# A change to a kernel

A Trainium2 kernel in Tile. Each change is traced through the code before it is run; then its result is given, and at the end why.

## The inputs

From the reference program:

~~~python
D_MODEL = 1024
BATCH = 1
SEQ = 256
DEPTH = 2
HEAD_DIM = 64
HY_WIDTH = D_MODEL // 2
HY_ORDER = 2
HY_FILT_HIDDEN = 64
HY_POS_BANDS = 16
HY_EMB = 1 + 2 * HY_POS_BANDS
HY_FAST_DECAY_PCT = 0.3
HY_SLOW_DECAY_PCT = 1.5
HY_DECAY_TARGET = 1e-2
WINDOWS = (128, 512, 2048)
DILATIONS = (1, 4, 16)
N_GROUPS = 3
HEADS_PER_GROUP = 4
N_ATT_HEADS = N_GROUPS * HEADS_PER_GROUP
ATT_WIDTH = N_ATT_HEADS * HEAD_DIM
ATT_OUT = HEADS_PER_GROUP * HEAD_DIM
REL_BUCKETS = 32
REL_MAX_DISTANCE = 1024
D_FF = (8 * D_MODEL // 3) // 128 * 128
N_BRANCH = 2
IN_WIDTH = 3 * HY_WIDTH + 3 * ATT_WIDTH
EPS = 1e-6
NEG = -1e30
kernel_name = "hybrid_hyena_dilated_attn_macaron"
_first_inputs = setup_inputs
_narrow_inputs = setup_inputs
~~~

The reference program's inputs, by name, type and shape:

~~~text
x: float32 [1, 256, 1024]
rel_bias: float32 [32, 12]
ffn1_norm: float32 [2, 1024]
ffn1_w_gate: float32 [2, 1024, 2688]
ffn1_w_up: float32 [2, 1024, 2688]
ffn1_w_down: float32 [2, 2688, 1024]
mix_norm: float32 [2, 1024]
w_in: float32 [2, 1024, 3840]
w_gate: float32 [2, 1024, 2048]
b_gate: float32 [2, 2048]
hy_conv_w: float32 [2, 3, 1536]
hy_conv_b: float32 [2, 1536]
hy_filt_w1: float32 [2, 33, 64]
hy_filt_b1: float32 [2, 64]
hy_filt_w2: float32 [2, 64, 64]
hy_filt_b2: float32 [2, 64]
hy_filt_w3: float32 [2, 64, 2048]
hy_skip: float32 [2, 2, 512]
q_norm: float32 [2, 64]
k_norm: float32 [2, 64]
w_hy_proj: float32 [2, 512, 1024]
w_at_proj: float32 [2, 256, 1024]
w_out: float32 [2, 1024, 1024]
ffn2_norm: float32 [2, 1024]
ffn2_w_gate: float32 [2, 1024, 2688]
ffn2_w_up: float32 [2, 1024, 2688]
ffn2_w_down: float32 [2, 2688, 1024]
~~~

## The kernel

This version passes the check below. Parts that the changes do not touch are left out, as marked.

~~~python
import math
from contextlib import ExitStack
import numpy as np
import concourse.bass as bass
import concourse.tile as tile
from concourse import mybir
from concourse._compat import with_exitstack
F32 = mybir.dt.float32
F32R = mybir.dt.float32r
AF = mybir.ActivationFunctionType
ALU = mybir.AluOpType
P = 128
DM = 1024
S = 256
NL = 2
DFF = 2688
KD = DM // P
MF = DFF // P
HW = 512
HD = 64
NBK = 32
REL_MAX = 1024
EPS = 1e-6
NEG = -1e30
BIG = 3e38
MAGIC = 12582912.0
NRAW = 4
NPAIR = 7
FEAT1 = (2, 3)
FILL = (0, 1, 0, 1)
FEAT = (1, 2)
WARM = 14
ROOM = (1.2, 2.2, 2.5, 1.5, 1.5)
MARGIN = 0.0
UNIT = 2.6
DEFER = 4
LEAD = 1
FW3 = (9, 18)
@with_exitstack
def hybrid_trunk(ctx: ExitStack, tc: tile.TileContext, a: dict, out: bass.AP):
    nc = tc.nc
    PSUM = bass.MemoryType.PSUM
    act, dve, pool = nc.scalar.activation, nc.vector, nc.gpsimd
    owed = [0.0]
    def counted(f):
        def g(**kw):
            owed[0] += 0.07 + 1.04e-3 * math.prod(kw["out"].shape[1:])
            return f(**kw)
        return g
    TT, TS, STT = [counted(f) for f in (dve.tensor_tensor, dve.tensor_scalar, dve.scalar_tensor_tensor)]
    wp = ctx.enter_context(tc.tile_pool(name="wp", bufs=1))
    cp = ctx.enter_context(tc.tile_pool(name="cp", bufs=1))
    gbp = ctx.enter_context(tc.tile_pool(name="gbp", bufs=1))
    ps = ctx.enter_context(tc.tile_pool(name="ps", bufs=1, space=PSUM))
    dr = ctx.enter_context(tc.tile_pool(name="dr", bufs=1, space=bass.MemoryType.DRAM))
    cnt = [0]
    def nm(s):
        cnt[0] += 1
        return f"{s}_{cnt[0]}"
    def bank(tag):
        return ps.tile([P, 512], F32, tag=tag, bufs={"acc": 3, "x": 3, "s": 2}[tag], name=nm(tag))
    def f32(t):
        return t.bitcast(F32)
    def mm(o, l, r, start, stop):
        nc.tensor.matmul(o, l, r, start=start, stop=stop)
    def split(hi, lo, src):
        act(out=hi, in_=src, func=AF.Copy)
        TT(out=lo, in0=src, in1=f32(hi), op=ALU.subtract)
    def three(o, wh, wl, xh, xl, start, stop):
        mm(o, wh, xh, start, False)
        mm(o, wh, xl, False, False)
        mm(o, wl, xh, False, stop)
    def transpose4(b, src):
        for q, ap in enumerate(src):
            nc.tensor.transpose(b[:, q * P:(q + 1) * P], ap, ident)
    srcs = []
    for l in range(NL):
        def ffn_w(w):
            for i in range(4):
                srcs.append((a[f"gx{w}"][l, i], DM))
            for m in range(2, MF):
                for g in range(2):
                    srcs.append((a[f"gu{w}"][l, m - 2, g].rearrange("p k c -> p (k c)"), DM))
                if w == 1 and m in FW3:
                    o = FW3.index(m)
                    srcs.append((a["fw3"][l][:, o * DM:(o + 1) * DM], DM))
            for k in range(MF):
                srcs.append((a[f"dn{w}"][l, k * P:(k + 1) * P], DM))
# ... lines 89 to 105 left out
    def loads(depth=NRAW):
        while ptr["dma"] < min(len(srcs), ptr["lo"] + depth):
            v = ptr["dma"]
            src, n = srcs[v]
            raws[v] = wp.tile([P, DM], F32, tag="raw", bufs=NRAW, name=nm("raw"))
            nc.sync.dma_start(raws[v][:, :n], src)
            ptr["dma"] += 1
    def pump_hi():
        v = ptr["hi"]
        if v >= min(ptr["dma"], ptr["done"] + NPAIR):
            return False
        n = srcs[v][1]
        pairs[v] = [wp.tile([P, DM], F32R, tag=t, bufs=NPAIR, name=nm(t)) for t in ("whi", "wlo")]
        act(out=pairs[v][0][:, :n], in_=raws[v][:, :n], func=AF.Copy)
        ptr["hi"] += 1
        return True
    def pump_lo(lead=0):
        v = ptr["lo"]
        if v >= ptr["hi"] - lead:
            return False
        n = srcs[v][1]
        hi, lo = pairs[v]
        TT(out=lo[:, :n], in0=raws.pop(v)[:, :n], in1=f32(hi)[:, :n], op=ALU.subtract)
        ptr["lo"] += 1
        loads()
        return True
    def pump(n=99, lead=0):
        loads()
        while n > 0 and (pump_hi() | pump_lo(lead)):
            n -= 1
    def retire(evac=None, n=1):
        ptr["done"] += n
        loads()
        first = getattr(evac, "first", False)
        if not first:
            pump_hi()
        late = evac() if evac is not None else None
        if first:
            pump_hi()
        pump_lo(LEAD)
        if late is not None:
            late()
        pump(lead=LEAD)
    def use():
        v = ptr["use"]
        ptr["use"] += 1
        return v
    side, urgent, pend = [], [], []
    due = {}
    def step(g):
        c = next(g, "end")
        if c == "end":
            due.pop(g, None)
            return c
        if c:
            due[g] = owed[0]
        return bool(c)
    def tick(room):
        for g in list(urgent):
            if due.get(g, 0.0) <= MARGIN and step(g) == "end":
                urgent.remove(g)
        live = [g for g in side if due.get(g, 0.0) <= MARGIN]
        while live and owed[0] < room:
            for g in list(live):
                c = step(g)
                if c == "end":
                    side.remove(g)
                if c:
                    live.remove(g)
                if owed[0] >= room:
                    break
    def passed(t):
        owed[0] = max(0.0, owed[0] - t)
        for g in due:
            due[g] -= t
    def flush():
        if pend:
            done, evac = pend.pop()
            retire(evac, done)
    def slot(fn, w, done=1, evac=None, room=0.0):
        if pend and getattr(pend[0][1], "first", False):
            flush()
        if room:
            tick(room)
        flush()
        while ptr["lo"] <= w:
            pump_lo()
        fn(*pairs[w])
        passed(UNIT)
        pend.append((done, evac))
    def drain(g):
        while g in side:
            if next(g, "end") == "end":
                side.remove(g)
    x = cp.tile([P, 2, DM], F32, name="x")
    ident = cp.tile([P, P], F32, name="ident")
    gT = cp.tile([P, KD], F32, name="gT")
    junk = cp.tile([P, 1], F32, name="junk")
    mhalf = cp.tile([P, 16], F32, name="mhalf")
    hT = [cp.tile([P, KD, S], F32R, name=f"hT{i}") for i in range(2)]
    dft = [cp.tile([P, 8, P], F32R, name=f"dft{i}") for i in range(2)]
    spec = cp.tile([P, 2, 4, HW], F32, name="spec")
    bias = cp.tile([P, 4, 640], F32, name="bias")
    qkg = cp.tile([P, NL, 2], F32, name="qkg")
    cw = cp.tile([P, NL, 4, 12], F32, name="cw")
    bg = cp.tile([P, NL, 16], F32, name="bg")
    gbs = {}
    def load_gain(gain):
        gb = gbp.tile([P, DM], F32, tag="gb", name=nm("gb"))
        nc.sync.dma_start(gb, gain.rearrange("(o d) -> o d", o=1).to_broadcast([P, DM]))
        gbs["gb"] = gb
    nst = {}
    def squares(j, h, acc=None, coef=None):
        if h == 0:
            nst[j] = gbp.tile([P, 2], F32, tag="ss", bufs=2, name=nm("ss"))
        sl = slice(h * 512, (h + 1) * 512)
        if acc is not None:
            STT(out=x[:, j, sl], in0=acc, scalar=coef, in1=x[:, j, sl], op0=ALU.mult, op1=ALU.add)
        sq = gbp.tile([P, 512], F32, tag="sq", name=nm("sq"))
        act(out=sq, in_=x[:, j, sl], func=AF.Square, scale=1.0 / 32.0, accum_out=nst[j][:, h:h + 1])
    def normalize(j, mid=None):
        v = gbp.tile([P, 1], F32, tag="v", bufs=2, name=nm("v"))
        TS(out=v, in0=nst[j][:, 0:1], scalar1=nst[j][:, 1:2], scalar2=EPS, op0=ALU.add, op1=ALU.add)
        r = gbp.tile([P, 1], F32, tag="r", bufs=2, name=nm("r"))
        pool.tensor_tensor(out=r, in0=v, in1=mhalf[:, :1], op=ALU.pow)
        if mid is not None:
            mid()
        xn = gbp.tile([P, DM], F32, tag="xn", name=nm("xn"))
# ... lines 234 to 240 left out
    def features(j, h):
# ... lines 242 to 244 left out
        b = b.rearrange("p (q t) -> p q t", q=4)
        if "gb" not in gbs:
            gs = [gT[:, 4 * h + q:4 * h + q + 1] for q in range(4)]
            for q in range(4):
                act(out=hi[:, q], in_=b[:, q], func=AF.Copy, scale=gs[q])
            def late():
                for q in range(4):
                    STT(out=lo[:, q], in0=b[:, q], scalar=gs[q], in1=f32(hi)[:, q], op0=ALU.mult, op1=ALU.subtract)
            return late
        act(out=hi, in_=b, func=AF.Copy)
        return lambda: TT(out=lo, in0=b, in1=f32(hi), op=ALU.subtract)
    def wstat(o, sl):
        def fn(wh, wl):
            for k in range(KD):
                three(o[:, sl], wh[:, k * P:(k + 1) * P], wl[:, k * P:(k + 1) * P],
                      hT[0][:, k, :], hT[1][:, k, :], k == 0, k == KD - 1)
        return fn
    def xstat(acc, i, n, js=(0, 1), c0=0, late=False):
        kk = DM // n
        def fn(wh, wl):
            for j in js:
                terms = ((0, wh), (1, wh), (0, wl)) if late else ((0, wh), (0, wl), (1, wh))
                for t, (x_, w_) in enumerate(terms):
                    for k in range(kk):
                        g = i * kk + k
                        mm(acc[j][:, c0:c0 + n], hT[x_][:, g, j * P:(j + 1) * P], w_[:, k * n:(k + 1) * n],
                           t == 0 and g == 0, t == 2 and g == KD - 1)
        return fn
    def opening(acc, evac, n):
        us = [use() for _ in range(4)]
        per = n // P
        def part(i, j):
            g, k = divmod(i, per)
            return xstat({j: acc[j][g]}, k, n, (j,), g * n if acc[j][0] is acc[j][-1] else 0, j == 0 and i > 1)
        for i in range(4):
            while ptr["lo"] <= us[i]:
                pump(1)
            part(i, 0)(*pairs[us[i]])
            if i in FEAT1:
                features(1, i - FEAT1[0])()
            for _ in range(FILL[i]):
                pump(1)
        evac(0)
        for i in range(4):
            u = us[i]
            slot(part(u - us[0], 1), u, evac=(lambda: evac(1)) if i == 3 else None)
    def proj_out(nk, lhs, coef, gain):
        acc = [[bank("x"), bank("acc")], [bank("acc"), bank("acc")]]
        def prod(k, js, hs=(0, 1)):
            def fn(wh, wl):
                for j in js:
                    xh, xl = lhs(k, j)
                    for h in hs:
                        sl = slice(h * 512, (h + 1) * 512)
                        mm(acc[j][h], xh, wh[:, sl], k == 0, False)
                        mm(acc[j][h], xh, wl[:, sl], False, False)
                    for h in hs:
                        sl = slice(h * 512, (h + 1) * 512)
                        mm(acc[j][h], xl, wh[:, sl], False, k == nk - 1)
            return fn
        if gain is not None:
            load_gain(gain)
        us = [use(), use()]
        for j in range(2):
            for k in range(2):
                slot(prod(k, (j,)), us[k], done=j, room=ROOM[4] if j == k else 0.0)
        for k in range(2, nk - DEFER):
            slot(prod(k, (0, 1)), use(), room=ROOM[4])
        us = [use() for _ in range(DEFER)]
        def group(j, h, i):
            while ptr["lo"] <= us[i]:
                pump_lo()
            prod(nk - DEFER + i, (j,), (h,))(*pairs[us[i]])
        flush()
        pump()
        if gain is None:
            for j, h in ((0, 0), (0, 1), (1, 0), (1, 1)):
                for i in range(DEFER):
                    group(j, h, i)
                sl = slice(h * 512, (h + 1) * 512)
                STT(out=x[:, j, sl], in0=acc[j][h], scalar=coef, in1=x[:, j, sl], op0=ALU.mult, op1=ALU.add)
                nc.sync.dma_start(out[j][:, sl], x[:, j, sl])
            return
        for j, h in ((0, 0), (0, 1), (1, 0)):
            for i in range(DEFER):
                group(j, h, i)
            squares(j, h, acc[j][h], coef)
            if (j, h) == (0, 1):
                normalize(0)
        lo = []
        for i in range(DEFER):
            group(1, 1, i)
            if i in FEAT:
                lo.append(features(0, len(lo)))
            ptr["done"] += 1
        loads()
        lo[0]()
        squares(1, 1, acc[1][1], coef)
        lo[1]()
        pump_hi()
        normalize(1)
        pump_lo()
    def ffn(l, w, gain, chains=()):
        with tc.tile_pool(name=nm("ffn"), bufs=1, reuse_waits="tile") as fp:
            hid2 = [fp.tile([P, 2, S], F32R, name=nm("hid")) for i in range(2)]
            hid = [[hid2[i][:, m, :] if m < 2 else fp.tile([P, S], F32R, name=nm("hid")) for m in range(MF)]
                   for i in range(2)]
            t2 = fp.tile([P, 4, 256], F32, tag="t2", name=nm("t2"))
            def evac(m):
                def ev(pb):
                    def fn():
                        t = fp.tile([P, S], F32, tag="t", bufs=2, name=nm("t"))
                        act(out=t, in_=pb[:, :S], func=AF.Tanh, scale=0.5)
                        STT(out=t, in0=t, scalar=1.0, in1=pb[:, :S], op0=ALU.add, op1=ALU.mult)
                        TT(out=t, in0=t, in1=pb[:, S:], op=ALU.mult)
                        act(out=hid[0][m], in_=t, func=AF.Copy)
                        return lambda: TT(out=hid[1][m], in0=t, in1=f32(hid[0][m]), op=ALU.subtract)
                    return fn
                return ev
            gens = [c(fp) for c in chains]
            for g in gens:
                next(g)
            fstate.clear()
            sls = (slice(0, S), slice(S, 2 * S))
            acc = [[bank("acc")] * 2 for _ in range(2)]
            def first(j):
                t, g, u = t2[:, j, :], acc[j][0][:, :256], acc[j][1][:, 256:]
                act(out=t, in_=g, func=AF.Tanh, scale=0.5)
                STT(out=t, in0=t, scalar=1.0, in1=g, op0=ALU.add, op1=ALU.mult)
                TT(out=t, in0=t, in1=u, op=ALU.mult)
                if j == 1:
                    g = turn()
                    due[g] = owed[0]
                    urgent.append(g)
            def turn():
                b = bank("x")
                transpose4(b, [t2[:, j, q * P:(q + 1) * P] for q in range(2) for j in range(2)])
                split(*[t.rearrange("p q s -> p (q s)") for t in hid2], b)
                yield True
            opening(acc, first, 256)
            side.extend(gens)
            for m in range(2, MF):
                pb = bank("acc")
                slot(wstat(pb, sls[0]), use(), room=ROOM[3])
                slot(wstat(pb, sls[1]), use(), evac=evac(m)(pb), room=ROOM[3])
                if w == 1 and m in FW3:
                    fw3_unit(FW3.index(m))
            proj_out(MF, lambda k, j: (hid[0][k][:, j * P:(j + 1) * P], hid[1][k][:, j * P:(j + 1) * P]), 0.25, gain)
            flush()
            for g in gens:
                drain(g)
    fstate = {}
    def fw3_unit(o):
        while fstate.get("want") != o:
            tick(ROOM[3])
            passed(1.0)
        st = fstate["st"]
        bs = {}
        def fn(wh, wl):
            for j in range(2):
                for d in range(2):
                    bs[j, d] = bank("x") if len(bs) < 2 else bank("s")
                    mm(bs[j, d], st[:, j * P:(j + 1) * P], wh[:, d * HW:(d + 1) * HW], True, False)
                    mm(bs[j, d], st[:, j * P:(j + 1) * P], wl[:, d * HW:(d + 1) * HW], False, True)
        slot(fn, use())
        fstate[o] = bs
    def filters(l):
        def gen(fp):
            fc = fp.tile([P, S + 2 * P + 2], F32, name=nm("fc"))
            nc.sync.dma_start(fc[:33, :S], a["zT"])
            nc.sync.dma_start(fc[:33, S:S + P], a["fw1"][l])
            nc.sync.dma_start(fc[:64, S + P:S + 2 * P], a["fw2"][l])
            nc.sync.dma_start(fc[:, S + 2 * P:], a["fb"][l])
            dec = gbp.tile([P, 2, HW], F32, tag="gb", name=nm("dec"))
            nc.sync.dma_start(dec, a["decay"].rearrange("j p c -> p j c"))
            two = gbp.tile([P, 2, HW], F32, tag="xn", name=nm("sd"))
            sds = {"00": two[:, 0, :], "01": two[:, 1, :], "10": fp.tile([P, HW], F32, name=nm("sd")),
                   "11": fp.tile([P, HW], F32, name=nm("sd"))}
            sdt = sds.get
            yield True
            def sine(dst, psb, b):
                arg, q = sdt("00")[:, :S], sdt("01")[:, :S]
                TS(out=arg, in0=psb, scalar1=b, scalar2=None, op0=ALU.add)
                TS(out=q, in0=arg, scalar1=1.0 / (2 * math.pi), scalar2=MAGIC, op0=ALU.mult, op1=ALU.add)
                yield False
                TS(out=q, in0=q, scalar1=MAGIC, scalar2=None, op0=ALU.subtract)
                c1 = 6.28125
                c2 = float(np.float32(2 * math.pi - c1))
                c3 = 2 * math.pi - c1 - c2
                for c in (c1, c2, c3):
                    STT(out=arg, in0=q, scalar=-c, in1=arg, op0=ALU.mult, op1=ALU.add)
                    if c == c1:
                        yield False
                TS(out=arg, in0=arg, scalar1=3.1415925, scalar2=-3.1415925, op0=ALU.min, op1=ALU.max)
                act(out=dst, in_=arg, func=AF.Sin)
                yield True
# ... lines 441 to 449 left out
            st = fp.tile([P, S], F32R, name=nm("st"))
            act(out=st, in_=h2, func=AF.Copy)
            TT(out=st[64:, :], in0=h2[64:, :], in1=f32(st)[64:, :], op=ALU.subtract)
            fstate["st"] = st
            sk = fp.tile([1, 2, HW], F32, tag="t2", name=nm("sk"))
            nc.sync.dma_start(sk, a["skip"][l].rearrange("(o n) c -> o n c", o=1))
            for o in range(2):
                fstate["want"] = o
                while o not in fstate:
                    yield True
                bs = fstate.pop(o)
                yield True
                sd, kd = {}, {}
                for j in range(2):
                    for d in range(2):
                        k = fp.tile([P, HW], F32, tag=f"k{j}{d}", name=nm("k"))
                        TT(out=k, in0=bs[j, d], in1=dec[:, j, :], op=ALU.mult)
                        if j == 0 and d == 1:
                            nc.vector.memset(k[0:1, :], 0.0)
                        kd[j, d] = k
                        yield False
                sq = gbp.tile([P, HW], F32, tag="sq", name=nm("sq"))
                for n, (j, d) in enumerate(kd):
                    b = bank("s") if n else sq
                    act(out=b, in_=kd[j, d], func=AF.Square)
                    sd[j, d] = sdt(f"{j}{d}")
                    TT(out=sd[j, d], in0=kd[j, 0], in1=kd[j, 1], op=ALU.subtract if d else ALU.add)
                    yield False
                    if n:
                        TT(out=sq, in0=sq, in1=b, op=ALU.add)
                        yield False
                def halves(j, src):
                    hl = [fp.tile([P, HW], F32R, tag=f"k{j}{d}", name=nm("hl")) for d in range(2)]
                    act(out=hl[0], in_=src, func=AF.Copy)
                    return hl, lambda: TT(out=hl[1], in0=src, in1=f32(hl[0]), op=ALU.subtract)
                yield True
                b = bank("s")
                transpose4(b, [sq[:, c * P:(c + 1) * P] for c in range(4)])
                v = fp.tile([P, 4], F32, tag="v", name=nm("v"))
                r = fp.tile([P, 4], F32, tag="r", name=nm("r"))
                counted(dve.tensor_reduce)(out=v, in_=b.rearrange("p (c t) -> p c t", c=4), axis=mybir.AxisListType.X,
                                           op=ALU.add)
                TS(out=v, in0=v, scalar1=EPS, scalar2=None, op0=ALU.add)
                pool.tensor_tensor(out=r, in0=v, in1=mhalf[:, :4], op=ALU.pow)
                yield True
                rb = fp.tile([P, 4, P], F32, tag="k00", name=nm("rb"))
                act(out=rb, in_=r.rearrange("p (c o) -> p c o", o=1).to_broadcast([P, 4, P]), func=AF.Copy)
                yield True
                b = bank("s")
                transpose4(b, [rb[:, c, :] for c in range(4)])
                nb = fp.tile([P, HW], F32, tag="k01", name=nm("nb"))
                act(out=nb, in_=b, func=AF.Copy)
                yield True
                for i in range(2):
                    for j in range(2):
                        t = sd[j, i]
                        TT(out=t, in0=t, in1=nb, op=ALU.mult)
                        if j == 0:
                            TT(out=t[0:1, :], in0=t[0:1, :], in1=sk[:, o, :], op=ALU.add)
                        yield False
                for i in range(2):
                    hls, lates = zip(*[halves(j, sd[j, i]) for j in range(2)])
                    yield True
                    for late in lates:
                        late()
                        yield late is lates[1]
                    fr = []
                    for j in range(2):
                        b = bank("s")
                        q = 2 * j + i
                        three(b, dft[0][:, q, :], dft[1][:, q, :], *hls[j], True, True)
                        fr.append(b)
                    e = sd[0, i]
                    act(out=e, in_=fr[0], func=AF.Copy)
                    for g, op in ((0, ALU.add), (1, ALU.subtract)):
                        TT(out=spec[:, o, 2 * g + i, :], in0=e, in1=fr[1], op=op)
                        yield g
        return gen
    def tables(fp):
        W = 2 * P - 1
        NV = 5 * W
        draw = bias.rearrange("p h c -> p (h c)")[:, :8 * P].rearrange("p (q c) -> p q c", q=8)
        oh = spec[:NBK + 1, 1].rearrange("p a c -> p (a c)")[:, :NV]
        vec = spec[:12, 0].rearrange("p a c -> p (a c)")[:, :NV]
        rb = fp.tile([NBK + 1, 12], F32, name="rb")
        nc.gpsimd.dma_start(draw, a["dft"])
        nc.gpsimd.dma_start(oh, a["onehot"])
        nc.vector.memset(rb[NBK:, :], NEG)
        nc.gpsimd.dma_start(rb[:NBK, :], a["rel"])
        nc.gpsimd.dma_start(qkg, a["qkg"])
# ... lines 540 to 542 left out
        for i in range(2):
            sl = slice(4 * i, 4 * i + 4)
            split(dft[0][:, sl], dft[1][:, sl], draw[:, sl])
            yield False
        TS(out=qkg[:, :, 0], in0=qkg[:, :, 0], scalar1=HD ** -0.5, scalar2=None, op0=ALU.mult)
        TS(out=bg, in0=bg, scalar1=0.5, scalar2=None, op0=ALU.mult)
# ... lines 549 to 554 left out
        scr = dr.tile([5, 4, P, W], F32, name="scr")
# ... lines 556 to 563 left out
    def mixer(l, gain):
        with tc.tile_pool(name=nm("mix"), bufs=1, reuse_waits="tile") as mp:
            x12 = [gbp.tile([P, 2, HW], F32, tag=t, name=nm("xg")) for t in ("gb", "xn")]
            u = [mp.tile([P, 2 * HW], F32R, name=nm("u")) for _ in range(2)]
            uj = [[u[i][:, j * HW:(j + 1) * HW] for i in range(2)] for j in range(2)]
            yhT = [t.rearrange("p (k s) -> p k s", k=4) for t in u]
            yaT = [mp.tile([P, 2, S], F32R, name=nm("yaT")) for _ in range(2)]
            cs = [mp.tile([P, 2, S + 2], F32, tag=t, name=nm("c")) for t in ("hhi", "hlo")]
# ... lines 572 to 574 left out
            v = mp.tile([P, 2, 768], F32, name=nm("v"))
            ready = set()
            tb = {}
            def conv(pr):
                sec, q0 = divmod(2 * pr, 4)
                def trans(c):
                    yield False
                    if q0 == 0:
                        tb[0], tb[1] = bank("x"), bank("x")
                    for i in range(2):
                        for j in range(2):
                            nc.tensor.transpose(tb[j][:, (q0 + i) * P:(q0 + i + 1) * P], c[:, i, 1 + j:1 + S:2], ident)
                    if q0 == 2:
                        for j in range(2):
                            if sec == 0:
                                split(uj[j][0], uj[j][1], tb[j])
                            else:
                                act(out=x12[sec - 1][:, j, :], in_=tb[j], func=AF.Copy)
                        ready.add(f"sec{sec}")
                    yield False
                def ev(pb):
                    def fn():
                        c = cs[pr % 2]
                        def nat(i, o):
                            return c[:, i, o:o + S].rearrange("p (s j) -> p s j", j=2)
                        pv = [pb[:, i * S:(i + 1) * S].rearrange("p (j s) -> p s j", j=2) for i in range(2)]
                        w = [[cw[:, l, t, 2 * pr + i:2 * pr + i + 1] for t in range(4)] for i in range(2)]
                        for i in range(2):
                            act(out=nat(i, 1), in_=pv[i], func=AF.Identity, scale=w[i][1], bias=w[i][3])
                        def taps():
                            for o, t in ((2, 0), (0, 2)):
                                for i in range(2):
                                    STT(out=nat(i, o), in0=pv[i], scalar=w[i][t], in1=nat(i, o), op0=ALU.mult,
                                        op1=ALU.add)
                            g = trans(c)
                            due[g] = owed[0]
                            urgent.append(g)
                        return taps
                    return fn
                return ev
            def part(tag):
                if tag[0] != "h":
                    return mp.tile([P, HW], F32R, tag=tag, name=nm("hl"))
                return mp.tile([P, 2, S + 2], F32R, tag=tag, name=nm("hl")).rearrange("p i s -> p (i s)")[:, :HW]
            def hyena():
                while "sec0" not in ready:
                    yield True
                yield True
                for o in range(2):
                    sd = [[mp.tile([P, HW], F32, tag=f"sd{g}{i}", name=nm("sd")) for i in range(2)] for g in range(2)]
                    tt = [[mp.tile([P, HW], F32, tag=f"tt{g}{i}", name=nm("tt")) for i in range(2)] for g in range(2)]
                    for i in range(2):
                        pb = []
                        for j in range(2):
                            b = bank("s")
                            q = 2 * j + i
                            three(b, dft[0][:, q, :], dft[1][:, q, :], uj[j][0], uj[j][1], True, True)
                            pb.append(b)
                        e = tt[i][0]
                        act(out=e, in_=pb[0], func=AF.Copy)
                        TT(out=sd[0][i], in0=e, in1=pb[1], op=ALU.add)
                        yield False
                        TT(out=sd[1][i], in0=e, in1=pb[1], op=ALU.subtract)
                        yield i == 0
                    for g in range(2):
                        kr, ki = spec[:, o, 2 * g, :], spec[:, o, 2 * g + 1, :]
                        (ur, ui), (t1, t2) = sd[g], tt[g]
                        for o_, i_, k_, op in ((t1, ur, kr, ALU.mult), (t2, ui, ki, ALU.mult), (t1, t1, t2, ALU.subtract),
                                               (ur, ur, ki, ALU.mult), (ui, ui, kr, ALU.mult), (ur, ur, ui, ALU.add)):
                            TT(out=o_, in0=i_, in1=k_, op=op)
                            yield False
                    pq = [[tt[g][0], sd[g][0]] for g in range(2)]
                    lates = []
                    for j, op in ((0, ALU.add), (1, ALU.subtract)):
                        ts = [tt[0][1], tt[1][1]] if j == 0 else pq[0]
                        tags = ("sd01", "sd11", "hhi", "hlo") if j == 0 else ("tt11", "tt10", "sd10", "sd01")
                        hl = []
                        for i in range(2):
                            TT(out=ts[i], in0=pq[0][i], in1=pq[1][i], op=op)
                            hl.append([part(t) for t in tags[2 * i:2 * i + 2]])
                            act(out=hl[i][0], in_=ts[i], func=AF.Copy)
                            yield False
                        for late in lates:
                            late()
                            yield False
                        for i in range(2):
                            TT(out=hl[i][1], in0=ts[i], in1=f32(hl[i][0]), op=ALU.subtract)
                            yield i == 1
                        b = bank("s")
                        for i in range(2):
                            q = 4 + 2 * j + i
                            three(b, dft[0][:, q, :], dft[1][:, q, :], *hl[i], i == 0, i == 1)
                        while f"sec{o + 1}" not in ready:
                            yield True
                        y = ts[0]
                        TT(out=y, in0=b, in1=x12[o][:, j, :], op=ALU.mult)
                        if o == 0:
                            act(out=uj[j][0], in_=y, func=AF.Copy)
                            lates = [lambda uu=uj[j], y=y: TT(out=uu[1], in0=y, in1=f32(uu[0]), op=ALU.subtract)]
                            if j == 1:
                                yield False
                                lates[0]()
                                yield True
                        else:
# ... lines 679 to 683 left out
                            act(out=hi, in_=b, func=AF.Copy)
                            yield False
                            TT(out=lo, in0=b, in1=f32(hi), op=ALU.subtract)
                ready.add("hyena")
            qkT = {}
            def qknorm(blk, qk):
                ss = mp.tile([P, 2, 8], F32, tag="ss", bufs=2, name=nm("ss"))
                rs = mp.tile([P, 2, 8], F32, tag="rs", bufs=2, name=nm("rs"))
                for j in range(2):
                    sq = gbp.tile([P, 512], F32, tag="sq", name=nm("sq"))
                    act(out=sq, in_=qk[:, j, :], func=AF.Square, scale=0.125)
                    yield True
                    counted(dve.tensor_reduce)(out=ss[:, j, :], in_=sq.rearrange("p (h d) -> p h d", d=HD),
                                            axis=mybir.AxisListType.X, op=ALU.add)
                    yield False
                TS(out=ss, in0=ss, scalar1=EPS, scalar2=None, op0=ALU.add)
                pool.tensor_tensor(out=rs.rearrange("p j h -> p (j h)"), in0=ss.rearrange("p j h -> p (j h)"),
                                   in1=mhalf, op=ALU.pow)
                yield True
                t = mp.tile([P, 4, S], F32, tag="qkT", bufs=3, name=nm("qkT"))
# ... lines 704 to 716 left out
            def attention():
                while len(qkT) < 3:
                    yield True
                def head(c, h, cols):
                    p0 = (h % 2) * 64
                    return qkT[c // 4][p0:p0 + 64, c % 4, cols]
                def blocks(j):
                    return ((0, 1), (0, 0), (1, 0), (2, 0)) if j == 0 else ((0, 1), (1, 1), (2, 1), (0, 0))
                at, den, ya = {}, {}, {}
                def scores(n):
# ... lines 727 to 732 left out
                    at[n] = mp.tile([P, 2, 512], F32, tag="qk", bufs=3, name=nm("at"))
                    sc = at[n][:, 0, :]
                    mx = mp.tile([P, 1], F32, tag="mx", bufs=2, name=nm("mx"))
                    den[n] = mp.tile([P, 1], F32, tag="den", bufs=4, name=nm("den"))
                    counted(dve.tensor_tensor_reduce)(out=sc, in0=b, in1=bias[:, h, j * P:j * P + 512], scale=-1.0,
                                                   scalar=BIG, op0=ALU.add, op1=ALU.min, accum_out=mx)
                    act(out=sc, in_=sc, func=AF.Exp, bias=mx, scale=-1.0, accum_out=den[n])
                def turn(n):
                    b = bank("x")
                    transpose4(b, [at[n][:, 0, q * P:(q + 1) * P] for q in range(4)])
                    act(out=at[n][:, 1, :], in_=b, func=AF.Copy)
                def values(n):
                    j, h = divmod(n, 4)
                    if h == 0:
                        ya[j] = mp.tile([P, 4, HD], F32, tag="ya", bufs=2, name=nm("ya"))
                    b = bank("x")
                    for c, (g, kj) in enumerate(blocks(j)):
                        mm(b[:, :HD], at[n][:, 1, c * P:(c + 1) * P], v[:, kj, (4 * g + h) * HD:(4 * g + h + 1) * HD],
                           c == 0, c == 3)
                    nc.vector.reciprocal(out=den[n], in_=den[n])
                    TS(out=ya[j][:, h, :], in0=b[:, :HD], scalar1=den[n], scalar2=None, op0=ALU.mult)
                def outs(j):
                    b = bank("x")
                    yf = ya[j].rearrange("p h d -> p (h d)")
                    for q in range(2):
                        nc.tensor.transpose(b[:, q * P:(q + 1) * P], yf[:, q * P:(q + 1) * P], ident)
                    tj = slice(j * P, (j + 1) * P)
                    split(yaT[0][:, :, tj], yaT[1][:, :, tj], b[:, :256].rearrange("p (q t) -> p q t", q=2))
                for n in range(11):
                    if 0 <= n - 1 < 8:
                        turn(n - 1)
                    if 0 <= n - 2 < 8:
                        while "v" not in ready:
                            yield True
                        values(n - 2)
# ... lines 768 to 771 left out
                    yield True
                ready.add("attention")
            sls = (slice(0, S), slice(S, 2 * S))
            def qkv_out(blk, n, acc):
                qk = mp.tile([P, 2, 512], F32, tag="qk", bufs=3, name=nm("qk")) if blk < 3 else None
                def fn(j):
                    if blk < 3:
                        act(out=qk[:, j, :], in_=acc[j], func=AF.Copy)
                        if j == 1:
                            side.append(qknorm(blk, qk))
                    else:
                        c0 = (blk - 3) * 512
                        act(out=v[:, j, c0:c0 + n], in_=acc[j][:, :n], func=AF.Copy)
                        if blk == 4 and j == 1:
                            ready.add("v")
                return fn
            for blk in range(5):
# ... lines 789 to 791 left out
                if blk == 0:
                    opening([[b] for b in acc], qkv_out(blk, n, acc), n)
                    gens = [hyena(), attention()]
                    side.extend(gens)
                    for pr in range(6):
                        pb = bank("acc")
                        slot(wstat(pb, sls[0]), use(), room=ROOM[0])
                        slot(wstat(pb, sls[1]), use(), evac=conv(pr)(pb), room=ROOM[0])
                else:
                    out_j = qkv_out(blk, n, acc)
                    def both(f=out_j):
                        f(0)
                        f(1)
                    both.first = True
                    for i in range(last + 1):
                        slot(xstat(acc, i, n), use(), evac=both if i == last else None,
                             room=ROOM[1])
            sg = {}
            def gate(m):
                pb = bank("acc")
                def ev():
                    sg[m] = spec[:, m // 4, m % 4, :]
                    for g in range(2):
                        act(out=sg[m][:, sls[g]], in_=pb[:, sls[g]], func=AF.Tanh, scale=0.5,
                            bias=bg[:, l, g * 8 + m:g * 8 + m + 1])
                slot(wstat(pb, sls[0]), use(), room=ROOM[2])
                slot(wstat(pb, sls[1]), use(), evac=ev, room=ROOM[2])
            yT = []
            def merge(m):
                pb = [bank("acc") for _ in range(2)]
                def prod(i):
                    def fn(wh, wl):
                        for n, off, yy, o in ((4, 0, yhT, pb[0]), (2, 4, yaT, pb[1])):
                            for k in range(n):
                                sl = slice((off + k) * P, (off + k + 1) * P)
                                three(o[:, i * S:(i + 1) * S], wh[:, sl], wl[:, sl], yy[0][:, k, :], yy[1][:, k, :],
                                      k == 0, k == n - 1)
                    return fn
                def ev():
                    t = [spec[:, m // 4, m % 4:m % 4 + 2, sls[g]] for g in range(2)]
                    for g in range(2):
                        STT(out=t[g], in0=t[g], scalar=1.0, in1=pb[g].rearrange("p (m s) -> p m s", m=2),
                            op0=ALU.add, op1=ALU.mult)
                    TT(out=t[0], in0=t[0], in1=t[1], op=ALU.add)
                    hi, lo = [y[:, m % 4:m % 4 + 2, :] for y in yT[m // 4]]
                    act(out=hi, in_=t[0], func=AF.Copy)
                    return lambda: TT(out=lo, in0=t[0], in1=f32(hi), op=ALU.subtract)
                slot(prod(0), use())
                slot(prod(1), use(), evac=ev)
            for m in range(8):
                gate(m)
            flush()
            for g in gens:
                while g in side:
                    tick(ROOM[2])
                    passed(1.0)
            for _ in range(2):
                yT.append([mp.tile([P, 4, S], F32R, tag=tg, bufs=3, name=nm("yT")) for tg in ("qk", "qkT")])
            for m in range(0, 8, 2):
                merge(m)
            proj_out(KD, lambda k, j: [yT[k // 4][i][:, k % 4, j * P:(j + 1) * P] for i in range(2)], 0.5, gain)
            flush()
    with tc.manual_schedule():
        nc.vector.memset(mhalf, -0.5)
        act(out=junk, in_=mhalf[:, :1], func=AF.Tanh)
        warm = spec[:, 0, 0, :P]
        nc.vector.memset(warm, 0.0)
        for h in range(2):
            nc.sync.dma_start(x[:, 0, h * 512:(h + 1) * 512], a["x"][0][:, h * 512:(h + 1) * 512])
        nc.scalar.dma_start(ident, a["ident"])
        nc.scalar.dma_start(gT, a["g0"])
        loads(3)
        nc.sync.dma_start(x[:, 1, :], a["x"][1])
        loads()
        b = bank("x")
        for _ in range(WARM):
            mm(b[:, :P], warm, warm, True, True)
        for h in range(2):
# ... lines 870 to 887 left out
def _t5_bucket(rel):
    half = NBK // 2
    exact = half // 2
    ret = np.where(rel > 0, half, 0)
    n = np.abs(rel)
    nf = np.maximum(n, 1).astype(np.float32)
    large = exact + (np.log(nf / np.float32(exact)) / np.float32(math.log(REL_MAX / exact))
                     * np.float32(half - exact)).astype(np.int32)
    large = np.minimum(large, half - 1)
    return ret + np.where(n < exact, n, large)
def _constants():
# ... lines 899 to 908 left out
    L = S
    t = np.linspace(0.0, 1.0, L, dtype=f)[:, None]
    ww = (f(2.0 * math.pi / L) * np.arange(L, dtype=f))[:, None]
    fr = np.linspace(1e-4, 15, 16, dtype=f)[None]
    fw = (fr * ww).astype(f)
    z = np.concatenate([t, np.cos(fw), -np.sin(fw)], axis=-1).astype(f)
    order = np.concatenate([np.arange(0, L, 2), np.arange(1, L, 2)])
    zT = z[order].T
    lo = math.log(1e-2) / 1.5
    hi = math.log(1e-2) / 0.3
    deltas = np.abs(np.linspace(lo, hi, HW, dtype=f))
    dec = np.exp(-t * deltas[None]).astype(f)
    decay = np.stack([dec[0::2], dec[1::2]])
    d = np.arange(-127, 128)
    onehot = np.zeros((NBK, 5, 255), f)
# ... lines 924 to 931 left out
def _layout(i):
    A = {n: np.asarray(v) for n, v in i.items()}
    L = NL
# ... lines 935 to 969 left out
def kernel(**inputs):
    import concourse.bacc as _bacc
    from concourse.bass_utils import run_bass_kernel_spmd as _run
    host = {**_layout(inputs), **_constants()}
    nc = _bacc.Bacc("TRN2", target_bir_lowering=False, num_devices=1)
    arrays, aps = {}, {}
    for n, v in host.items():
        arrays[f"in_{n}"] = v
        aps[n] = nc.dram_tensor(f"in_{n}", v.shape, mybir.dt.from_np(v.dtype), kind="ExternalInput").ap()
    out = nc.dram_tensor("out_0", (2, P, DM), F32, kind="ExternalOutput").ap()
# ... lines 980 to 985 left out
~~~

## The check

Each version is built for the chip and then run in the instruction-level simulator with its race detector on. The run must end, and the outputs must be finite and agree with the reference within bounds. A version can fail by a data race, a semaphore race, a deadlock, NaN or inf, wrong values, a read of memory that it has not written, or a refusal by the build. The simulator fills memory that was never written with NaN and refuses most reads of bytes that still belong to an earlier tile. Tile gives a tile its slot at its first write; tiles of one tag take their slots in the order in which the code first writes them, while other ready work may be reordered; a deadlock over slots is found when the kernel is built.

## Change 1, to the kernel above

~~~diff
--- before.py
+++ after.py
@@ -35,7 +35,7 @@
 UNIT = 2.6
 DEFER = 4
 LEAD = 1
-FW3 = (9, 18)
+FW3 = (10,20)
 @with_exitstack
 def hybrid_trunk(ctx: ExitStack, tc: tile.TileContext, a: dict, out: bass.AP):
     nc = tc.nc
@@ -474,7 +474,7 @@
                     act(out=b, in_=kd[j, d], func=AF.Square)
                     sd[j, d] = sdt(f"{j}{d}")
                     TT(out=sd[j, d], in0=kd[j, 0], in1=kd[j, 1], op=ALU.subtract if d else ALU.add)
-                    yield False
+                    yield True
                     if n:
                         TT(out=sq, in0=sq, in1=b, op=ALU.add)
                         yield False
~~~

### Trace

1. The hunks.
- Hunk 1: `FW3` goes from (9, 18) to (10, 20). It moves the two `a["fw3"]` entries in `srcs` and the `fw3_unit` calls in `ffn` (w == 1). It touches tags "raw", "whi", "wlo", PSUM tags "x" (3 slots) and "s" (2 slots), and `fstate`.
- Hunk 2: in `filters`, the yield between `b = bank("s")`/Square and `TT(out=sq, in0=sq, in1=b)` becomes True. It touches tags "s", "sq" and `due`.

2. Do the source order and the use order still agree? `ffn_w` appends on `if w == 1 and m in FW3`, and `ffn` calls `fw3_unit(FW3.index(m))` on the same condition, after both slots of m. MF = 2688/128 = 21, so m runs 2..20 and 20 is reached. `o` is 0 at m=10 and 1 at m=20, with slices [0:1024] and [1024:2048]. The match holds.

3. What follows `fw3_unit(1)`? Before, m=19 and m=20 came after it. Now the loop ends and `proj_out` starts at once. `bs[j, d] = bank("x") if len(bs) < 2 else bank("s")` takes two "x" tiles (bs00, bs01) and two "s" tiles (bs10, bs11).

4. Can `bank("x")` in `proj_out` get a slot? `acc[0][0]` is the third "x" tile. First slot, j=0, k=0, `room=ROOM[4]`: `tick` steps the chain, which runs `bs = fstate.pop(o)` and `yield True`, and then leaves `live`. `fn` writes `acc[0][0]` with bs00 and bs01 unread: three live tiles in three slots. The third slot held the "x" tile before bs00. Its readers (`turn`'s split, or the o=0 `TT(out=k, ...)`) were written earlier, since `fw3_unit(1)` spins until `fstate.get("want")` is 1. That fits without a fourth slot. Later, `features` needs "x" only after the bs readers are issued (step 6).

5. The "acc" tag: `acc[0][1]`, `acc[1][0]`, `acc[1][1]` fill three slots. The m=20 `pb` is evacuated by the `flush()` inside `fw3_unit`'s slot, before any of them is written.

6. Does the o=1 chain advance during `proj_out`? The slots are 4 opening ones (room at (0,0) and (1,1)), then k=2..16, 15 slots with room 1.5: 17 ticks. A `TT` of 512 columns adds 0.07+0.53 = 0.60 to `owed`; `pump_lo` of 1024 adds about 1.13; `passed(2.6)` clears it. So each tick allows about three TTs or one True yield.
- Tick 1: pop. Ticks 2-3: the four `k` products, which free bs00..bs11.
- Four squares trips, now each ending in True: about 4 ticks.
- Then the True yields at the transposes, `r`, `rb`, `nb`: 4-5 ticks.
- Normalising: about 2 ticks. The halves and spectra for i=0,1: about 6.
The total is near 19, so the tail may outlast the 17 ticks.

7. If it does, do shared tags collide? `load_gain(gain)` writes a "gb" tile (one slot) held by `dec`. Its last reader is `TT(out=k, ..., in1=dec[:, j, :])` at o=1, now written after the `load_gain` DMA on the SP queue. The DMA must wait for `dec`'s release. Weight loads issued after it on `nc.sync` queue behind it.

8. Follow that order. `load_gain` precedes slot (0,0). The four `dec` readers come at ticks 2-3, at slots (1,1) and k=2. What stands before them on DVE? Slot (0,0) `flush` runs `retire`, which calls `loads()` after the gain DMA, then `pump_hi`, `pump_lo`. With NPAIR=7 ahead and NRAW=4 raw slots, `ptr["dma"]` sits up to `lo`+4. Each retire advances `lo` by one. Retires before the last reader: fw3 (done 1), (0,0) and (0,1) (done 0), (1,0) before... tick 2 precedes that flush; tick 3 at k=2 precedes the (1,1) flush. So `lo` advances about twice, consuming raws already issued before `load_gain`. The DVE readers do not depend on a blocked DMA, and bs comes from a pair already split. No cycle here: the gain DMA only stalls briefly.

9. The tail: `squares` writes tag "sq" and `normalize` writes tag "xn", held by `two` (sd00, sd01). `sq`'s last reader is `transpose4(b, [sq...])`, near tick 9, well before. `two` is read until `TT(out=spec..., in0=e, in1=fr[1])` with `e = sd[0, 1]`, the chain's very last steps. After the k-loop no tick runs; leftovers are issued only in `drain(g)`, after `normalize(0)` writes `xn`. If any remain, the `xn` writer precedes `two`'s last readers in program order under `tc.manual_schedule()`, and waits on them: a cycle.

10. Count closely. Tick 2: k00, k01, k10 (1.8). Tick 3: k11, n=0 (True). Ticks 4, 5, 6: n=1, 2, 3. Tick 7: last add, then True. 8: transpose, `r`. 9: `rb`. 10: `nb`. 11: 1.2, then 1.8. 12: two steps plus halves, True. 13: lates, True. 14: i=0 spectra, `yield g` 0 then 1. 15: halves. 16: lates. 17: `fr`, g=0 (0.6, False), g=1 (1.2, True). All readers of `two` are issued at tick 17, provided `due` ≤ 0 at each tick. `due` is `owed` within a tick, below 2.6, so `passed` clears it; `owed` returns to 0 when tick plus `pump_lo` stays under 2.6. Tick 2: 1.8+1.13 = 2.93 leaves 0.33; tick 3 still reaches True at 1.53? k11 gives 0.93, n=0 proceeds. Tick 11 leaves about 0.3; tick 12 costs 0.3+1.2+0.6 = 2.1 ≥ 1.5, so halves slip one tick. Even from 0, 1.2+0.6 = 1.8 stops it. The count is 18, exceeding 17.

11. Hunk 2 alone: one "s" tile is held across a slot, with no other "s" user printed in `proj_out`.

12. The `xn` write lines in `normalize` are left out. The final spectra steps fall into `drain`, behind the `xn` writer, which needs `two` released. Forecast: a slot deadlock at build.

Verdict before the run: it deadlocks (chance of passing: 14 in 100).

### Result

The version deadlocked.

~~~text
DeadlockException: Deadlock detected!
Tile raw_400_2360 (needed by I-2361, InstDMACopy from kernel.py::111) is waiting for a slot of tag 'raw' of pool 'wp' (bufs=4); all of that tag's slots are held by raw_376_2223, raw_379_2243, raw_382_2261, raw_383_2264.
Tile xn_389_2301 (needed by I-2302, InstTensorScalarPtr from kernel.py::48) is waiting for a slot of tag 'xn' of pool 'gbp' (bufs=1); all of that tag's slots are held by sd_76_241.
If the tiles on a line above must be live at the same time, raise bufs= for their tag or give some of them another tag.
  line 980, in kernel: with tile.TileContext(nc) as tc:
~~~

## Trying a fix

Step 9 found this: xn_389_2301, needed by I-2302, is the normalize tile, and sd_76_241 is `two`, read by chain steps left for `drain(g)`. The raw_400_2360 line is likely its consequence, with `pump_lo` readers behind I-2302 on VectorE. The repair finishes `side` before the tail.

~~~diff
--- before.py
+++ after.py
@@ -311,4 +311,7 @@
         for k in range(2, nk - DEFER):
             slot(prod(k, (0, 1)), use(), room=ROOM[4])
+        while side:
+            tick(ROOM[4])
+            passed(1.0)
         us = [use() for _ in range(DEFER)]
         def group(j, h, i):
~~~

Every leftover reader of `two` and of the filter's `sq` now stands before `squares` and `normalize` write those tags. Both `fw3_unit` calls are past, so the loop ends, and the chain needs only tag "s" banks while `acc` holds one "x" and three "acc" slots. `FW3` and the new yield stay. The risk is a second slot conflict in left-out lines or a shifted order in the mixer; both look small. Chance of passing: 88 in 100.

The patched version passed the check.

The pass confirms that issuing the rest of `side` before the tail removes the slot wait; the patched version was not run on a chip. The patch cures the fault and keeps both hunks. It moves the leftover chain steps from `drain(g)` to a point ahead of the deferred groups. By the printed code the loop could also stand later, just before the first `squares`; that was not tried. The reading of the raw line as a consequence involved left-out lines, and hunk 2 was not tested alone.

## Why change 1 failed

By Tile's slot rule, a new tile gets the one "xn" slot only once every accessor of `two` has run. The last readers of `two` and the `xn` write I-2302 are all VectorE instructions. Under `tc.manual_schedule()` those readers stay behind the write, as the code issues them, so they cannot free the slot that it waits for. With `FW3 = (9, 18)`, the slots of m=19 and m=20 gave the o=1 chain four more ticks, and hunk 2's True yields were absent.

On a chip. The build stops while the instructions are being ordered, so no program exists and nothing reaches a chip.

The trace in hindsight. The deciding steps were 9, which named `two` holding "xn" against `normalize(0)`, and 10, which counted 18 ticks against 17. The recount agrees on 18, but step 10 is false in giving tick 12 a cost of 0.3 + 1.2 + 0.6 = 2.1. Tick 11 leaves 0.34, so tick 12 stops after one step at 0.34 + 1.2 = 1.55 ≥ 1.5, and the last normalising step and the halves fall in tick 13. Step 6 is false in saying that each squares trip ends in True: for n = 1, 2, 3 the True yield is followed by the add and its `yield False`, as step 10 counts them. Its estimate of near 19 was one too high. The first listing in step 10, ending at tick 17, was corrected within that step.

Step 8 is false in "Each retire advances `lo` by one", but its count of two advances is right. Four retires precede tick 3, with done 1, 0, 0 and 1. In a retire with done 0, `pump_hi` is stopped by `ptr["done"] + NPAIR`, and `pump_lo(LEAD)` returns False because `lo` is already one behind `hi`. Its conclusion stands, since the message names no "gb" wait.

Step 12 rested on the left-out `xn` write in `normalize`. The message and the pass of the patched version bear it out.

To carry over. When a change starts a side generator later or adds True yields to it, count the ticks it needs against the ticks left. Under a manual schedule, where the two are on one engine, check that its last use of a borrowed tile is issued before the main path first writes the tile that needs the same slot.
